# A change to a kernel

A Trainium2 kernel in raw Bass. Each change is traced through the code before it is run; then its result is given, and at the end why.

## The inputs

From the reference program:

~~~python
D_MODEL = 1024
BATCH = 1
SEQ = 1024
DEPTH = 1
CHUNK = 64
Q_BLOCK = 128
MEM_LEN = 256
POOL_WIDTH = D_MODEL
POOL_WINDOWS = (2, 4, 8, 16)
POOL_GROUPS = len(POOL_WINDOWS)
POOL_GROUP_DIM = POOL_WIDTH // POOL_GROUPS
DIFF_HEADS = 8
DIFF_HEAD_DIM = 64
DIFF_WIDTH = DIFF_HEADS * 2 * DIFF_HEAD_DIM
LAMBDA_INIT_BASE = 0.8
LAMBDA_INIT_AMP = 0.6
LAMBDA_INIT_RATE = 0.3
REL_BUCKETS = 32
REL_MAX_DIST = 128
CROSS_HEADS = 4
CROSS_HEAD_DIM = D_MODEL // CROSS_HEADS
D_FF = 4 * D_MODEL
IN_WIDTH = POOL_WIDTH + 3 * DIFF_WIDTH
EPS = 1e-6
NEG_INF = -1e30
kernel_name = "hybrid_pool_diffattn_gated_encoder"
_drawn_inputs = setup_inputs
def setup_inputs(seed: int = 0) -> dict:
    key = jax.random.key(seed)
    ks = jax.random.split(key, 32)
    f32 = jnp.float32
    def nrm(k, shape, fan_in):
        return jax.random.normal(k, shape, f32) * (fan_in ** -0.5)
    def gain(k, shape):
        return 1.0 + 0.05 * jax.random.normal(k, shape, f32)
    L = DEPTH
    return {
        "x": jax.random.normal(ks[0], (BATCH, SEQ, D_MODEL), f32),
        "mem": jax.random.normal(ks[1], (BATCH, MEM_LEN, D_MODEL), f32),
        "norm_mix_g": gain(ks[2], (L, D_MODEL)),
        "w_in": nrm(ks[3], (L, D_MODEL, IN_WIDTH), D_MODEL),
        "w_pool_group": nrm(ks[4], (L, POOL_GROUPS, POOL_GROUP_DIM, POOL_GROUP_DIM), POOL_GROUP_DIM),
        "pool_scale": gain(ks[5], (L, POOL_WIDTH)),
        "w_a_proj": nrm(ks[6], (L, POOL_WIDTH, D_MODEL), POOL_WIDTH),
        "lambda_q1": 0.1 * jax.random.normal(ks[7], (L, DIFF_HEAD_DIM), f32),
        "lambda_k1": 0.1 * jax.random.normal(ks[8], (L, DIFF_HEAD_DIM), f32),
        "lambda_q2": 0.1 * jax.random.normal(ks[9], (L, DIFF_HEAD_DIM), f32),
        "lambda_k2": 0.1 * jax.random.normal(ks[10], (L, DIFF_HEAD_DIM), f32),
        "subln_g": gain(ks[11], (L, 2 * DIFF_HEAD_DIM)),
        "rel_bias": 0.1 * jax.random.normal(ks[12], (REL_BUCKETS, DIFF_HEADS), f32),
        "w_b_proj": nrm(ks[13], (L, DIFF_WIDTH, D_MODEL), DIFF_WIDTH),
        "w_gate": nrm(ks[14], (L, D_MODEL, 2 * D_MODEL), D_MODEL),
        "b_gate": 0.01 * jax.random.normal(ks[15], (L, 2 * D_MODEL), f32),
        "w_out": nrm(ks[16], (L, D_MODEL, D_MODEL), D_MODEL),
        "norm_cross_g": gain(ks[17], (L, D_MODEL)),
        "norm_mem_g": gain(ks[18], (L, D_MODEL)),
        "w_cq": nrm(ks[19], (L, D_MODEL, D_MODEL), D_MODEL),
        "w_ckv": nrm(ks[20], (L, D_MODEL, 2 * D_MODEL), D_MODEL),
        "w_co": nrm(ks[21], (L, D_MODEL, D_MODEL), D_MODEL),
        "norm_mlp_g": gain(ks[22], (L, D_MODEL)),
        "w_ff1": nrm(ks[23], (L, D_MODEL, D_FF), D_MODEL),
        "w_ff2": nrm(ks[24], (L, D_FF, D_MODEL), D_FF),
        "final_norm_g": gain(ks[25], (D_MODEL,)),
    }
def setup_inputs(seed=0):
    import zlib
    import numpy as np
    out = dict(_drawn_inputs(seed))
    spreads = {}
    factors = {'lambda_k1': 200.0,
     'lambda_q2': 8.0,
     'lambda_k2': 8.0,
     'subln_g': 2.698,
     'b_gate': 8.0,
     'norm_cross_g': 8.0,
     'norm_mem_g': 8.0,
     'lambda_q1': 64.0,
     'norm_mlp_g': 6.488}
    for name, (base, spread) in spreads.items():
        noise = np.random.default_rng([zlib.crc32(name.encode()), seed]).standard_normal(out[name].shape)
        drawn = base * np.exp(spread * noise) if base else spread * noise
        out[name] = __import__('jax').numpy.asarray(drawn.astype(out[name].dtype))
    for name, factor in factors.items():
        out[name] = (out[name] * factor).astype(out[name].dtype)
    return out
~~~

## The kernel

This version passes the check below. Parts that the changes do not touch are left out, as marked.

~~~python
from contextlib import ExitStack
import concourse.bass as bass
from concourse import mybir
F32 = mybir.dt.float32
F32R = mybir.dt.float32r
ALU = mybir.AluOpType
ACT = mybir.ActivationFunctionType
AX = mybir.AxisListType
P = 128
S = 1024
D = 1024
KT = D // P
ST = S // P
HALF = 512
HEADS = 8
DH = 64
MEM = 256
CHEADS = 4
CDH = D // CHEADS
CSTEPS = CHEADS * ST // 2
CHUNKS = 4
GROUPS = 4
# ... lines 23 to 26 left out
BL = BW + P
ZP = 16
J_QKV = 0
J_MIXB = J_QKV + 3 * HEADS
J_U = J_MIXB + 2 * KT
J_GRP = J_U + KT
J_MIXA = J_GRP + 2
J_OUT = J_MIXA + 2 * KT
J_CQ = J_OUT + KT
J_CKV = J_CQ + KT
J_CO = J_CKV + 2 * KT
# ... lines 38 to 40 left out
H_U = 2 * J_U
H_GRP = 2 * J_GRP
H_MIXA = H_GRP + 16
H_OUT = H_MIXA + 4 * KT
H_CQ = H_OUT + 2 * KT
H_CKV = H_CQ + 2 * KT
# ... lines 47 to 50 left out
def build(nc, x, mem, norm_mix_g, w_in, w_pool_group, pool_scale, w_a_proj,
# ... lines 52 to 55 left out
    with ctx:
        origin = (nc.sbuf_base + 63) // 64 * 64
        sizes = {}
        def at(name, shape, dt, offset):
            n = 4
            for s in shape[1:]:
                n *= s
            sizes[name] = (offset, offset + n)
            return nc.alloc_sbuf_tensor_at(name, shape, dt, offset=origin + offset)
        K = 1024
        RX, RY, RR, RW, RL = 0, 64 * K, 128 * K, 160 * K, 184 * K
        XH = at("x_hi", [P, KT, S], F32R, RX)
        XL = at("x_lo", [P, KT, S], F32R, RX + 32 * K)
        YH = at("y_hi", [P, KT, S], F32R, RY)
        YL = at("y_lo", [P, KT, S], F32R, RY + 32 * K)
        XN = at("x_natural", [P, ST, D], F32, RR)
        O32 = at("attn_out", [P, HEADS, S], F32, RR)
        M32 = at("gated_sum", [P, KT, S], F32, RR)
        HT = at("residual", [P, KT, S], F32, RR)
        WR = at("w_raw", [P, 2, KT, P], F32, RW)
        WH = at("w_hi", [P, 2, KT, P], F32R, RW + 8 * K)
        WL = at("w_lo", [P, 2, KT, P], F32R, RW + 16 * K)
# ... lines 78 to 84 left out
        IDN = small("ident", [P, P])
        ONES = small("ones", [P, 8])
        CC = small("vectors", [P, 8 * KT + 1])
        GV = CC[:, 0:5 * KT].rearrange("p (i k) -> p i k", k=KT)
        PSC = CC[:, 5 * KT:6 * KT]
        BG = CC[:, 6 * KT:8 * KT]
        GSUB = small("subln", [P, 1])
        SS = small("sum_squares", [P, 8])
        VAR = small("variance", [P, 8])
        SQR = small("root", [P, 8])
        R8 = small("rstd", [P, 8])
        LAM = small("lambda_parts", [P, 8])
# ... lines 97 to 100 left out
        LFREE = o
        QA = at("q_stack", [P, 2, S], F32R, RY)
        KH = at("k_hi_twice", [P, 2, S], F32R, RY + 8 * K)
        KL = at("k_lo_twice", [P, 2, S], F32R, RY + 16 * K)
        ATH = at("probs_t_hi", [P, ST, 2 * P], F32R, RY + 24 * K)
# ... lines 106 to 109 left out
        VL = at("v_lo", [P, ST, P], F32R, LFREE + 8 * K)
        Q32 = at("q_full", [P, S], F32, LFREE)
        K32 = at("k_full", [P, S], F32, LFREE + 4 * K)
        VT = at("v_t", [P, S], F32, LFREE)
# ... lines 114 to 121 left out
        GF = at("first_gates", [P, 2, S], F32, LFREE)
        GT = at("gate_in", [P, 2, HALF], F32, LFREE)
        GS = at("gate", [P, 2, HALF], F32, LFREE + 4 * K)
        AT32 = at("gated_a", [P, 2, HALF], F32, LFREE + 8 * K)
        U32 = at("u_padded", [P, ZP + S], F32, LFREE)
# ... lines 127 to 133 stand in the diff
        CQ32 = at("cq_full", [P, 2, HALF], F32, LFREE)
        MN = at("mem_natural", [P, 2, D], F32, LFREE + 8 * K)
        MSQ = at("mem_squared", [P, D], F32, LFREE + 4 * K)
        MTH = at("mem_t_hi", [P, KT, MEM], F32R, RY)
        MTL = at("mem_t_lo", [P, KT, MEM], F32R, RY + 8 * K)
        CKH = at("ck_hi", [P, KT, MEM], F32R, RY + 16 * K)
        CKL = at("ck_lo", [P, KT, MEM], F32R, RY + 24 * K)
        CVH = at("cv_hi", [P, 2, D], F32R, RY + 32 * K)
        CVL = at("cv_lo", [P, 2, D], F32R, RY + 40 * K)
        CVT = at("cv_t", [P, KT, MEM], F32, RY + 50 * K)
        CP = at("cross_probs", [P, 2, 2 * MEM], F32, RY + 58 * K)
        PTH = at("cross_probs_t_hi", [P, 2, S], F32R, LFREE)
# ... lines 146 to 148 left out
        HG = at("h_gained", [P, KT, S], F32, RY)
# ... lines 150 to 152 left out
        row_scratch = nc.dram_tensor("row_scratch", (HEADS, BL), F32, kind="Internal").ap()
        bias_scratch = nc.dram_tensor("bias_scratch", (HEADS, P * (BL + 1)), F32, kind="Internal").ap()
        def bank(name, n=1):
            return ctx.enter_context(nc.psum_tensor(name, [P, n * 512], F32))
        G = [bank("half0"), bank("half1")]
        SC = bank("score_banks", 2)
# ... lines 159 to 164 stand in the diff
        w_loaded = [sem("w_loaded_even"), sem("w_loaded_odd")]
        w_hi_split = sem("w_hi_split")
        w_split = sem("w_split")
        half_done = sem("half_done")
        half_read = sem("half_read")
# ... lines 170 to 184 left out
        rstd_ready = sem("rstd_ready")
# ... lines 186 to 220 left out
        summed = sem("summed")
        pad_set = sem("pad_set")
        pool_step = sem("pool_step")
        pooled = sem("pooled")
# ... lines 225 to 231 stand in the diff
        acc_zeroed = sem("acc_zeroed")
        h_hi = sem("h_hi")
        h_sq = sem("h_sq")
        h_lo = sem("h_lo")
# ... lines 236 to 238 left out
        mem_loaded = sem("mem_loaded")
        mem_sq = sem("mem_sq")
        mem_scaled = sem("mem_scaled")
# ... lines 242 to 244 left out
        ck_hi = sem("ck_hi")
        cvt_ready = sem("cvt_ready")
        cv_hi = sem("cv_hi")
        cv_lo = sem("cv_lo")
# ... lines 249 to 261 left out
        e_sq = sem("e_sq")
        e_acc = sem("e_acc")
        e_gained = sem("e_gained")
        et_ready = sem("et_ready")
# ... lines 266 to 271 stand in the diff
            return w[:, c0:c0 + P].rearrange("(k p) n -> p k n", p=P)
        w_in_, w_gate_, w_out_, w_a_, w_b_ = w_in[0], w_gate[0], w_out[0], w_a_proj[0], w_b_proj[0]
        w_cq_, w_ckv_, w_co_, w1_, w2_ = w_cq[0], w_ckv[0], w_co[0], w_ff1[0], w_ff2[0]
        def pairs(p):
            return (ST - 1 - p) // 2 + 1
# ... lines 277 to 282 stand in the diff
            for t in range(4):
                sp.dma_start(XN[:, t, :], x_rows[t]).then_inc(x_loaded[t], 16)
            sp.dma_start(IDN[:], identity).then_inc(ident_loaded, 16)
            row = 0
# ... lines 287 to 291 left out
            sp.dma_start(WR[:, 0], cols(w_in_, D)).then_inc(w_loaded[0], 16)
            for t in range(4, ST):
                sp.dma_start(XN[:, t, :], x_rows[t]).then_inc(x_loaded[t], 16)
            sp.dma_start(WR[:, 1], cols(w_in_, 2 * D)).then_inc(w_loaded[1], 16)
# ... lines 296 to 301 left out
            def load_w(src, slot, t=None):
                if t is not None:
                    sp.wait_ge(w_split, t - 1)
# ... lines 305 to 309 left out
            src = row_scratch[0:1, 0:1]
# ... lines 311 to 315 left out
            def bias_view(h, p0, n, width):
                src = bias_scratch[h, P - 1 + BL * p0:P - 1 + BL * p0 + 1]
# ... lines 318 to 321 left out
            def head_loads(h, c, par):
                t = J_QKV + 3 * h
                src = row_scratch[bass.ds(h, 1), 0:1]
# ... lines 325 to 332 left out
                sp.dma_start(BT[64:128, 0:S], bias_at(h, 64, 64, S)).then_inc(bias_loaded, 16)
            def bias_at(h, p0, n, width):
                src = bias_scratch[bass.ds(h, 1), P - 1 + BL * p0:P - 1 + BL * p0 + 1]
# ... lines 336 to 340 left out
            def loop_loads(t0, n, views):
                with sp.Fori(0, n) as i:
                    for s_, v in enumerate(views(i)):
                        load_w(v, s_, t0 + 2 * i + s_)
            def c_at(w, c):
                return w[:, bass.ds(c, P)].rearrange("(k p) n -> p k n", p=P)
            for j in range(2):
                load_w(cols(w_gate_, D + j * P), j, J_MIXB + j)
            for j in range(2):
                load_w(cols(w_b_, j * P), j, J_MIXB + 2 + j)
# ... lines 351 to 362 stand in the diff
            x_cols = x[0].rearrange("(t p) d -> p t d", p=P)
            for j in range(2):
                load_w(cols(w_out_, j * P), j, J_OUT + j)
            for j in range(2):
                sp.wait_ge(summed, 2 * KT)
                sp.dma_start(XC[:, j], x_cols[:, :, j * P:(j + 1) * P]).then_inc(xcol_loaded[j], 16)
            with sp.Fori(1, KT // 2) as i:
                for j in range(2):
                    load_w(c_at(w_out_, i * 2 * P + j * P), j, J_OUT + 2 * i + j)
                    sp.wait_ge(half_done, H_OUT + 4 * i + 2 * j - 2)
                    sp.dma_start(XC[:, j], x_cols[:, :, bass.ds(i * 2 * P + j * P, P)]).then_inc(xcol_loaded[j], 16)
            loop_loads(J_CQ, KT // 2, lambda i: (c_at(w_cq_, i * 2 * P), c_at(w_cq_, i * 2 * P + P)))
            sp.wait_ge(rows_read, 2 * N_CROSS)
            for j in range(2):
                sp.dma_start(MN[:, j, :], mem[0, j * P:(j + 1) * P, :]).then_inc(mem_loaded, 16)
# ... lines 378 to 395 left out
        def _(pool):
            nc.gpsimd.memset(BT[:], 8 * NEG).then_inc(mask_set, 1)
            def split(slot, t, loaded, freed):
                pool.wait_ge(w_loaded[slot], loaded)
                if freed is not None:
                    pool.wait_ge(half_done, freed)
                own_wait(nc.gpsimd.tensor_scalar(WH[:, slot], WR[:, slot], 1.0, 1.0, ALU.mult,
                                                 ALU.mult), mask_set, 1).then_inc(w_hi_split, 1)
                pool.wait_ge(w_hi_split, t + 1)
                nc.gpsimd.tensor_tensor(WL[:, slot], WR[:, slot], WH[:, slot].bitcast(F32),
                                        ALU.subtract).then_inc(w_split, 1)
            def k_hi_copy(h):
                pool.wait_ge(w_split, 3 * h + 3)
                for m in range(2):
# ... lines 410 to 412 left out
                    own_wait(nc.gpsimd.tensor_scalar(KH[rr, m, :], KH[r, m, :].bitcast(F32), 1.0, 1.0, ALU.mult,
                                                     ALU.mult), mask_set, 1).then_inc(k_hi_copied, 1)
# ... lines 415 to 425 left out
            for t in range(3 * (HEADS - 1), 3 * HEADS):
                split(t % 2, t, 16 * (t // 2) + 16, 2 * t - 2)
            k_hi_copy(HEADS - 1)
            with pool.Fori(J_MIXB // 2, J_GRP // 2) as i:
                for j in range(2):
# ... lines 431 to 437 stand in the diff
                with pool.Fori(1, (t1 - t0) // 2) as i:
                    for j in range(2):
# ... lines 440 to 446 stand in the diff
            mm = nc.tensor.matmul
            def job_half(slot, hf, ah, al, ks=range(KT), ready=None, fresh=True):
                r = slice(hf * HALF, (hf + 1) * HALF)
                acc = G[hf][:, :]
                for k in ks:
                    if ready is not None:
                        ready(k)
                    mm(acc, WH[:, slot, k, :], ah[:, k, r], start=fresh and k == 0, stop=False)
                    mm(acc, WH[:, slot, k, :], al[:, k, r], start=False, stop=False)
                    ins = mm(acc, WL[:, slot, k, :], ah[:, k, r], start=False, stop=(k == KT - 1))
                if ks[-1] == KT - 1:
                    ins.then_inc(half_done, 1)
            def start_half(t, H):
                if t is not None:
                    pe.wait_ge(w_split, t + 1)
                if H is not None:
                    pe.wait_ge(half_read, H - 1)
            def job(slot, t, H, ah, al, ready=None):
                for hf in range(2):
                    start_half(t if hf == 0 else None, H + hf)
                    job_half(slot, hf, ah, al, ready=(lambda k, hf=hf: ready(hf, k)) if ready else None)
# ... lines 468 to 478 left out
            def x_transposes(hf, k):
# ... lines 480 to 482 left out
                for t in range(4):
# ... lines 484 to 486 left out
                    ins = nc.tensor.transpose(TB[n % 4][:, t * P:(t + 1) * P],
# ... lines 488 to 491 left out
            def rows(hf, bank=NB):
                for t in range(4):
                    ins = mm(bank[:, t * P:(t + 1) * P], R8[:, 4 * hf + t:4 * hf + t + 1].to_broadcast([P, P]),
                             IDN[:], start=True, stop=True)
                ins.then_inc(rows_ready, 1)
            def stats(sq, t0=0, n=ST):
                for t in range(n):
                    ins = mm(NB[:, t0 + t:t0 + t + 1], sq[:, t * P:(t + 1) * P], ONES[:, 0:1], start=True,
# ... lines 500 to 518 left out
            def v_transposes(h):
                pe.wait_ge(half_read, 6 * h + 6)
                pe.wait_ge(probs_t_read, 8 * h)
                for t in range(ST):
                    ins = nc.tensor.transpose(TP[:, t * P:(t + 1) * P], VT[:, t * P:(t + 1) * P], IDN[:])
                ins.then_inc(vt_ready, 1)
            def scores(h, p, m):
# ... lines 526 to 532 left out
                for c in range(0, kl, HALF):
                    w = min(HALF, kl - c)
                    mm(SC[:, c:c + w], QA[:, m, q * P:(q + 1) * P], KH[:, m, c:c + w], start=True, stop=False)
                    ins = mm(SC[:, c:c + w], QA[:, m, q * P:(q + 1) * P], KL[:, m, c:c + w],
                             start=False, stop=True)
                ins.then_inc(scores_ready, 1)
            def probs_t(h, p):
# ... lines 540 to 543 left out
                for t in range(2 * pairs(p)):
                    ins = nc.tensor.transpose(TP[:, t * P:(t + 1) * P], PM0[:, p % 3, t * P:(t + 1) * P], IDN[:])
                ins.then_inc(probs_t_ready, 1)
            def attend(h, g):
# ... lines 548 to 550 left out
                for t in range(nb):
                    mm(OP[:, 0:2 * P], VH[:, t, :], ATH[:, t, :], start=(t == 0), stop=False)
                    mm(OP[:, 0:2 * P], VH[:, t, :], ATL[:, t, :], start=False, stop=False)
                    ins = mm(OP[:, 0:2 * P], VL[:, t, :], ATH[:, t, :], start=False, stop=(t == nb - 1))
                ins.then_inc(out_ready, 1)
            def piece(par, h, i):
# ... lines 557 to 561 left out
                job_half(slot, hf, XH, XL, ks=[2 * kk, 2 * kk + 1])
            def head_norm(h, hf):
                if hf == 0:
                    pe.wait_ge(rstd_ready, h + 2)
                else:
# ... lines 567 to 573 stand in the diff
                    for _ in range(n):
                        if made < (24 if more else 16):
                            piece(par, h, made)
                            made += 1
                for p in range(ST):
# ... lines 579 to 616 left out
            job(0, J_MIXB + 2, H_MIXB + 4, YH, YL, ready=y_tile_ready)
            job(1, J_MIXB + 3, H_MIXB + 6, YH, YL)
            with pe.Fori(2, KT) as i:
                job(0, i * 2 + J_MIXB, i * 4 + H_MIXB, XH, XL)
                job(1, i * 2 + (J_MIXB + 1), i * 4 + (H_MIXB + 2), YH, YL)
            jobs(J_U, H_U, KT // 2, XH, XL)
            n = H_GRP
# ... lines 624 to 646 stand in the diff
            def out_job(slot, t, H, loaded, ready=None):
                for hf in range(2):
                    start_half(t if hf == 0 else None, H + hf)
                    if hf == 0:
                        pe.wait_ge(xcol_loaded[slot], loaded)
                    for t4 in range(4):
                        mm(G[hf][:, t4 * P:(t4 + 1) * P], XC[:, slot, 4 * hf + t4, :], IDN[:],
# ... lines 654 to 660 stand in the diff
                    out_job(j, i * 2 + (J_OUT + j), i * 4 + (H_OUT + 2 * j), i * 16 + 16)
            def normed_first_job(t, H, norm, rows0, ready, acc_count):
                start_half(t, H)
                job_half(0, 0, YH, YL, ready=lambda k: ready(0, k))
                pe.wait_ge(h_acc, acc_count)
# ... lines 666 to 668 left out
                pe.wait_ge(rstd_ready, norm)
# ... lines 670 to 672 left out
                rows(1)
            normed_first_job(J_CQ, H_CQ, N_CROSS, 2 * N_CROSS - 2, lambda hf, k: pe.wait_ge(h_lo, 2 * k + hf + 1),
                             2 * KT)
            job(1, J_CQ + 1, H_CQ + 2, YH, YL)
            with pe.Fori(1, KT // 2) as i:
# ... lines 678 to 684 stand in the diff
                for t in range(2):
                    ins = nc.tensor.transpose(TB[k % 4][:, t * P:(t + 1) * P], MN[:, t, k * P:(k + 1) * P], IDN[:])
                ins.then_inc(mt_ready, 1)
            def mem_job(slot, t, H, ready=None):
                start_half(t, H)
                for k in range(KT):
                    if ready:
                        ready(k)
                    acc = G[slot][:, 0:MEM]
                    mm(acc, WH[:, slot, k, :], MTH[:, k, :], start=(k == 0), stop=False)
                    mm(acc, WH[:, slot, k, :], MTL[:, k, :], start=False, stop=False)
                    ins = mm(acc, WL[:, slot, k, :], MTH[:, k, :], start=False, stop=(k == KT - 1))
# ... lines 697 to 715 stand in the diff
                    pe.wait_ge(cs_exp, 2 * s - 2)
                for qq in range(2):
                    q = 2 * j + qq
                    acc = SC[:, (s % 2) * HALF + qq * MEM:(s % 2) * HALF + (qq + 1) * MEM]
                    a = slice(q * P, (q + 1) * P)
                    for d in range(2):
                        kk = 2 * c + d
                        mm(acc, XH[:, kk, a], CKH[:, kk, :], start=(d == 0), stop=False)
                        mm(acc, XH[:, kk, a], CKL[:, kk, :], start=False, stop=False)
                        ins = mm(acc, XL[:, kk, a], CKH[:, kk, :], start=False, stop=(d == 1))
# ... lines 726 to 731 stand in the diff
                    for qq in range(2):
                        b = (s % 2) * HALF + t * MEM + qq * P
                        ins = nc.tensor.transpose(TP[:, b:b + P],
                                                  CP[:, s % 2, qq * MEM + t * P:qq * MEM + (t + 1) * P], IDN[:])
                ins.then_inc(cpt_ready, 1)
            def cross_out(v):
                c, hf, dt = v // 4, v // 2 % 2, v % 2
                pe.wait_ge(cpt_lo, 4 * c + 2 * hf + 2)
                pe.wait_ge(half_read, H_CA + v - 1)
                r = slice(hf * HALF, (hf + 1) * HALF)
                cc = slice((2 * c + dt) * P, (2 * c + dt + 1) * P)
                for t in range(2):
                    mm(G[v % 2][:, :], CVH[:, t, cc], PTH[:, t, r], start=(t == 0), stop=False)
                    mm(G[v % 2][:, :], CVH[:, t, cc], PTL[:, t, r], start=False, stop=False)
                    ins = mm(G[v % 2][:, :], CVL[:, t, cc], PTH[:, t, r], start=False, stop=(t == 1))
# ... lines 747 to 753 stand in the diff
                if 0 < s <= CSTEPS:
                    cross_probs_t(s - 1)
                if s >= 3:
                    cross_out(s - 3)
            jobs(J_CO, H_CO, KT // 2, XH, XL,
                 first=lambda hf, k: pe.wait_ge(half_read, H_CA + 4 * (k // 2) + 2 * hf + k % 2 + 1))
            normed_first_job(J_MLP, H_MLP, N_CROSS + 2, 2 * N_CROSS,
# ... lines 761 to 765 left out
            def down(c):
                t0 = J_MLP + KT
                h0 = H_MLP + 2 * KT
                job(0, c * 16 + t0, c * 32 + h0, XH, XL,
                    ready=lambda hf, k: pe.wait_ge(f_lo, c * 16 + (2 * k + hf + 1)))
# ... lines 771 to 785 left out
            for t in range(ST):
# ... lines 787 to 790 left out
                for k in range(KT):
                    ins = nc.tensor.transpose(b[:, k * P:(k + 1) * P], HG[:, k, t * P:(t + 1) * P], IDN[:])
                ins.then_inc(et_ready, 1)
        @block.scalar
        def _(act):
            A = nc.scalar.activation
            def root(norm):
                act.wait_ge(var_ready, norm)
                A(SQR[:], VAR[:], ACT.Sqrt).then_inc(root_ready, 1)
            for hf in range(2):
# ... lines 801 to 809 left out
                for k in range(KT):
                    act.wait_ge(xt_ready, 8 * hf + k + 1)
                    A(XH[:, k, hf * HALF:(hf + 1) * HALF], TB[k % 4], ACT.Copy,
                      scale=GV[:, 0, k:k + 1]).then_inc(xt_hi, 1)
# ... lines 814 to 878 left out
            for i in range(2):
                for hf in range(2):
                    act.wait_ge(half_read, H_MIXB + 2 * i + hf + 1)
                    g = GF[:, 1 - i, hf * HALF:(hf + 1) * HALF]
                    A(g, g, ACT.Sigmoid, bias=BG[:, KT + i:KT + i + 1]).then_inc(gate_done, 1)
            for hf in range(2):
                for k in range(KT):
# ... lines 886 to 888 left out
                    A(YH[:, k, hf * HALF:(hf + 1) * HALF], O32[:, k, hf * HALF:(hf + 1) * HALF],
                      ACT.Copy).then_inc(y_hi, 1)
            def gates(n, H, bias0):
                for hf in range(2):
                    act.wait_ge(half_read, H + hf + 1)
                    own_wait(A(GS[:, hf, :], GT[:, hf, :], ACT.Sigmoid, bias=BG[:, bass.ds(n + bias0, 1)]),
# ... lines 895 to 934 stand in the diff
                    nc.scalar.copy(CVH[:, t, r * HALF:(r + 1) * HALF],
                                   TP[:, t * HALF:(t + 1) * HALF]).then_inc(cv_hi, 1)
            def cross_probs_hi(s):
                c, j = divmod(s, 4)
                act.wait_ge(cpt_ready, s + 1)
                if c:
                    act.wait_ge(half_done, H_CA + 4 * (c - 1) + 2 * (j // 2) + 2)
                b = (s % 2) * HALF
                nc.scalar.copy(PTH[:, :, j * 2 * P:(j + 1) * 2 * P],
                               TP[:, b:b + HALF].rearrange("p (t c) -> p t c", t=2)).then_inc(cpt_hi, 1)
            for s in range(CSTEPS + 3):
                if 0 < s <= CSTEPS:
                    cross_probs_hi(s - 1)
                if s < CSTEPS:
# ... lines 949 to 951 left out
                    for qq in range(2):
                        b = (s % 2) * HALF + qq * MEM
                        A(CP[:, s % 2, qq * MEM:(qq + 1) * MEM], SC[:, b:b + MEM], ACT.Exp,
                          scale=CDH ** -0.5, bias=NM[:, s % 2, qq:qq + 1],
                          accum_out=LS[:, s % 2, qq:qq + 1]).then_inc(cs_exp, 1)
# ... lines 957 to 991 left out
        def _(dve):
            V = nc.vector
            steps = [0]
            def rstd(norm, src, count=None):
                V.tensor_scalar(VAR[:], src, 1.0 / count, EPS, ALU.mult, ALU.add).then_inc(var_ready, 1)
                dve.wait_ge(root_ready, norm)
                V.reciprocal(R8[:], SQR[:]).then_inc(rstd_ready, 1)
# ... lines 999 to 1037 left out
            def take(dst, hf, H):
                dve.wait_ge(half_done, H + hf + 1)
                V.tensor_tensor(dst, G[hf][:, :], RB[:, hf * HALF:(hf + 1) * HALF], ALU.mult).then_inc(half_read, 1)
# ... lines 1041 to 1182 left out
            def los(dst_h, dst_l, src, hi_sem, hi0, lo_sem):
                for hf in range(2):
                    for k in range(KT):
                        r = slice(hf * HALF, (hf + 1) * HALF)
                        dve.wait_ge(hi_sem, hi0 + 8 * hf + k + 1)
                        V.tensor_tensor(dst_l[:, k, r], src[:, k, r], dst_h[:, k, r].bitcast(F32),
                                        ALU.subtract).then_inc(lo_sem, 1)
            los(YH, YL, O32, y_hi, 0, y_lo)
            dve.wait_ge(y_lo, 2 * KT)
            for i in range(2):
                for hf in range(2):
                    n = 2 * i + hf
                    dve.wait_ge(gate_done, n + 1)
                    dve.wait_ge(half_done, H_MIXB + 4 + n + 1)
                    V.tensor_tensor(M32[:, i, hf * HALF:(hf + 1) * HALF], G[hf][:, :],
                                    GF[:, 1 - i, hf * HALF:(hf + 1) * HALF], ALU.mult).then_inc(half_read, 1)
            dve.wait_ge(half_read, H_MIXB + 8)
            with dve.Fori(2, KT) as i:
# ... lines 1201 to 1203 left out
                for hf in range(2):
                    dve.wait_ge(gate_done, i * 2 + hf + 1)
                    dve.wait_ge(half_done, i * 4 + (H_MIXB + 3 + hf))
                    V.tensor_tensor(M32[:, bass.ds(i, 1), hf * HALF:(hf + 1) * HALF], G[hf][:, :], GS[:, hf, :],
                                    ALU.mult).then_inc(half_read, 1)
            dve.wait_ge(half_read, H_U)
            for b in (U32, WA, WB):
# ... lines 1211 to 1221 stand in the diff
                    w = 1 << e
                    if stepn:
                        dve.wait_ge(pool_step, stepn)
                    V.tensor_tensor(dst[:, ZP:ZP + S], src[:, ZP:ZP + S], src[:, ZP - w:ZP + S - w],
                                    ALU.add).then_inc(pool_step, 1)
                    stepn += 1
                    src = dst
                w = 2 << g
                dve.wait_ge(pool_step, stepn)
# ... lines 1231 to 1263 stand in the diff
                    dve.wait_ge(half_done, i * 4 + (H_MIXA + 3 + hf))
                    dve.wait_ge(summed, i * 2 + hf)
# ... lines 1266 to 1273 stand in the diff
            def h_parts(i, n, hf, gain):
                r = slice(hf * HALF, (hf + 1) * HALF)
                dve.wait_ge(h_hi, i + 1)
                V.scalar_tensor_tensor(out=YL[:, n, r], in0=HT[:, n, r], scalar=GV[:, gain, n:n + 1],
                                       in1=YH[:, n, r].bitcast(F32), op0=ALU.mult,
                                       op1=ALU.subtract).then_inc(h_lo, 1)
# ... lines 1280 to 1282 left out
            for n in range(KT):
                for hf in range(2):
                    dve.wait_ge(half_done, H_OUT + 2 * n + hf + 1)
                    V.tensor_copy(HT[:, n, hf * HALF:(hf + 1) * HALF], G[hf][:, :]).then_inc(half_read, 1)
                    dve.wait_ge(half_read, H_OUT + 2 * n + hf + 1)
                    h_parts(2 * n + hf, n, hf, 1)
            dve.wait_ge(stats_ready, 2 * HEADS + 1)
            rstd(N_CROSS, NB[:, 0:8], D)
# ... lines 1291 to 1296 stand in the diff
                    take(CQ32[:, hf, :], hf, H_CQ + 2 * n)
                    dve.wait_ge(cq_hi, 2 * n + hf + 1)
# ... lines 1299 to 1321 stand in the diff
                    c = slice(r_ * HALF, (r_ + 1) * HALF)
                    V.tensor_tensor(CVL[:, t, c], TP[:, t * HALF:(t + 1) * HALF], CVH[:, t, c].bitcast(F32),
                                    ALU.subtract).then_inc(cv_lo, 1)
            def cross_max(s):
# ... lines 1326 to 1330 left out
                V.tensor_scalar(NM[:, s % 2, :], CMX[:, s % 2, :], -(CDH ** -0.5), None,
                                ALU.mult).then_inc(cs_neg, 1)
            def cross_norm(s):
# ... lines 1334 to 1336 left out
                for qq in range(2):
                    p = CP[:, s % 2, qq * MEM:(qq + 1) * MEM]
                    V.tensor_scalar(p, p, RL2[:, s % 2, qq:qq + 1], None, ALU.mult).then_inc(cp_ready, 1)
# ... lines 1340 to 1430 left out
N_CROSS = 2 + HEADS
def residual_static(act, A, nc, n, H, gain, c0, HT, YH, GV, SQ, half_read, h_hi, h_acc, h_sq):
    for hf in range(2):
# ... lines 1434 to 1463 left out
~~~

## The check

Each version is built for the chip and then run in the instruction-level simulator with its race detector on. The run must end, and the outputs must be finite and agree with the reference within bounds. A version can fail by a data race, a semaphore race, a deadlock, NaN or inf, wrong values, a read of memory that it has not written, or a refusal by the build. The simulator fills memory that was never written with NaN and refuses most reads of bytes that still belong to an earlier tile.

## Change 1, to the kernel above

~~~diff
--- before.py
+++ after.py
@@ -127,7 +127,6 @@
         WA = at("window_a", [P, ZP + S], F32, LFREE + 4 * K + 64)
         WB = at("window_b", [P, ZP + S], F32, LFREE + 8 * K + 128)
         PL = at("pooled", [P, S], F32, LFREE + 12 * K + 192)
-        YG = at("pool_mapped", [P, 2, S], F32, LFREE)
         XC = at("x_columns", [P, 2, ST, P], F32, LFREE)
         SQ = at("h_squared", [P, 2, HALF], F32, LFREE + 8 * K)
         ACC = at("sum_of_squares", [P, S], F32, LFREE + 12 * K)
@@ -159,6 +158,7 @@
         TP = bank("transpose_banks", 2)
         OP = bank("out_bank")
         NB = bank("stats_bank")
+        GB = [G[0][:, :], G[1][:, :], SC[:, 0:HALF], SC[:, HALF:S]]
         TB = [TP[:, 0:HALF], TP[:, HALF:S], SC[:, 0:HALF], SC[:, HALF:S]]
         def sem(name):
             return ctx.enter_context(nc.semaphore(name))
@@ -225,7 +225,6 @@
         pool_hi = sem("pool_hi")
         pool_lo = sem("pool_lo")
         yg_hi = sem("yg_hi")
-        yg_lo = sem("yg_lo")
         m_hi = sem("m_hi")
         m_lo = sem("m_lo")
         xcol_loaded = [sem("xcol_loaded_even"), sem("xcol_loaded_odd")]
@@ -266,6 +265,7 @@
         et_read = sem("et_read")
         et_read2 = sem("et_read2")
         out_stored = [sem("out_stored_even"), sem("out_stored_odd")]
+        GROUP_LOADS = 48
         N_VEC = 8
         N_CONST = 5
         def cols(w, c0):
@@ -277,6 +277,7 @@
         def block_scores(p, m):
             return PM0[:, p % 3, :] if m == 0 else PM1[:, p % 2, :]
         block = ctx.enter_context(nc.Block())
+        M_ORDER = [(hf, k) for hf in range(2) for k in range(KT - 1)] + [(0, KT - 1), (1, KT - 1)]
         @block.sync
         def _(sp):
             x_rows = x[0].rearrange("(t p) d -> t p d", p=P)
@@ -351,12 +352,12 @@
             with sp.Fori(2, KT) as i:
                 load_w(c_at(w_gate_, (i + KT) * P), 0, J_MIXB + 2 * i)
                 load_w(c_at(w_b_, i * P), 1, J_MIXB + 2 * i + 1)
-            loop_loads(J_U, KT // 2, lambda i: (c_at(w_in_, i * 2 * P), c_at(w_in_, i * 2 * P + P)))
+            loop_loads(J_U, KT // 2, lambda i: (c_at(w_in_, i * (-2 * P) + (D - P)), c_at(w_in_, i * (-2 * P) + (D - 2 * P))))
             for j in range(2):
                 sp.wait_ge(w_split, J_GRP + j - 1)
                 for gl in range(2):
                     for kt in range(2):
-                        src = w_pool_group[0, 2 * j + gl, kt * P:(kt + 1) * P, :]
+                        src = w_pool_group[0, GROUPS - 1 - 2 * j - gl, kt * P:(kt + 1) * P, :]
                         dst = WR[:, j, 4 * gl + 2 * kt:4 * gl + 2 * kt + 2, :].rearrange("p b n -> p (b n)")
                         sp.dma_start(dst, src).then_inc(w_loaded[j], 16)
             loop_loads(J_MIXA, KT, lambda i: (c_at(w_gate_, i * P), c_at(w_a_, i * P)))
@@ -431,7 +432,7 @@
                     split(j, 2 * i + j, 16 * i + 16, 4 * i + 2 * j - 2)
             for j in range(2):
                 split(j, J_GRP + j, 16 * (J_GRP // 2) + 64, H_GRP - 2 + 2 * j)
-            extra = 48
+            extra = GROUP_LOADS
             def splits(t0, t1, h0, per_job, first2):
                 for j in range(2):
                     split(j, t0 + j, 16 * (t0 // 2) + 16 + extra, first2[j])
@@ -440,7 +441,8 @@
                         split(j, t0 + 2 * i + j, i * 16 + (16 * (t0 // 2) + 16 + extra),
                               h0 + per_job * (2 * i + j - 1))
             splits(J_MIXA, J_CKV, H_MIXA, 2, (H_GRP + 8, H_GRP + 16))
-            splits(J_CKV, J_CO, H_CKV, 1, (H_CKV - 2, H_CKV))
+            for j in range(2):
+                split(j, J_CKV + j, 16 * (J_CKV // 2) + 16 + extra, H_CKV - 2 + 2 * j)
             splits(J_CO, J_END, H_CO, 2, (H_CKV + 2 * KT - 1, H_CKV + 2 * KT))
         @block.tensor
         def _(pe):
@@ -567,7 +569,7 @@
                     pe.wait_ge(rows_read, 2 * h + 3)
                 rows(hf)
             def head(h, par, first=False, more=True):
-                split = ((1, 2), (2, 1), (2, 1)) + ((1, 1),) * 4 + ((1, 0),) if more else ((1, 1),) * 6 + ((0, 0),) * 2
+                split = ((1, 2), (2, 1), (2, 1)) + ((1, 1),) * 3 + ((1, 0),) * 2 if more else ((1, 1),) * 6 + ((0, 0),) * 2
                 made = 0
                 def fill(n):
                     nonlocal made
@@ -624,23 +626,24 @@
             for j in range(2):
                 pe.wait_ge(w_split, J_GRP + j + 1)
                 for gl in range(2):
-                    g = 2 * j + gl
-                    pe.wait_ge(pool_lo, 2 * g + 2)
-                    for nt in range(2):
-                        for hf in range(2):
+                    g = GROUPS - 1 - 2 * j - gl
+                    pe.wait_ge(pool_lo, KT - 2 * g)
+                    for i in range(4):
+                        hf, nt = divmod(i, 2)
+                        if n < H_GRP + 2:
                             pe.wait_ge(half_read, n - 1)
-                            r = slice(hf * HALF, (hf + 1) * HALF)
-                            for kt in range(2):
-                                b = 4 * gl + 2 * kt + nt
-                                mm(G[hf][:, :], WH[:, j, b, :], YH[:, 2 * g + kt, r], start=(kt == 0), stop=False)
-                                mm(G[hf][:, :], WH[:, j, b, :], YL[:, 2 * g + kt, r], start=False, stop=False)
-                                ins = mm(G[hf][:, :], WL[:, j, b, :], YH[:, 2 * g + kt, r], start=False,
-                                         stop=(kt == 1))
-                            ins.then_inc(half_done, 1)
-                            n += 1
+                        elif n >= H_GRP + 4:
+                            pe.wait_ge(half_read, n - 3)
+                        r = slice(hf * HALF, (hf + 1) * HALF)
+                        for kt in range(2):
+                            b = 4 * gl + 2 * kt + nt
+                            mm(GB[i], WH[:, j, b, :], YH[:, 2 * g + kt, r], start=(kt == 0), stop=False)
+                            mm(GB[i], WH[:, j, b, :], YL[:, 2 * g + kt, r], start=False, stop=False)
+                            ins = mm(GB[i], WL[:, j, b, :], YH[:, 2 * g + kt, r], start=False, stop=(kt == 1))
+                        ins.then_inc(half_done, 1)
+                        n += 1
             job(0, J_MIXA, H_MIXA, XH, XL)
-            job(1, J_MIXA + 1, H_MIXA + 2, YH, YL,
-                ready=lambda hf, k: pe.wait_ge(yg_lo, k + 1))
+            job(1, J_MIXA + 1, H_MIXA + 2, YH, YL)
             with pe.Fori(1, KT) as i:
                 job(0, i * 2 + J_MIXA, i * 4 + H_MIXA, XH, XL)
                 job(1, i * 2 + (J_MIXA + 1), i * 4 + (H_MIXA + 2), YH, YL)
@@ -654,7 +657,7 @@
                            start=(t4 == 0), stop=False)
                     job_half(slot, hf, XH, XL, fresh=False,
                              ready=(lambda k, hf=hf: ready(hf, k)) if ready else None)
-            out_job(0, J_OUT, H_OUT, 16, ready=lambda hf, k: pe.wait_ge(m_lo, 8 * hf + k + 1))
+            out_job(0, J_OUT, H_OUT, 16, ready=lambda hf, k: pe.wait_ge(m_lo, M_ORDER.index((hf, k)) + 1))
             out_job(1, J_OUT + 1, H_OUT + 2, 16)
             with pe.Fori(1, KT // 2) as i:
                 for j in range(2):
@@ -678,7 +681,6 @@
                 for j in range(2):
                     job(j, i * 2 + (J_CQ + j), i * 4 + (H_CQ + 2 * j), YH, YL)
             pe.wait_ge(mem_scaled, 2)
-            pe.wait_ge(half_done, H_CKV)
             for k in range(KT):
                 if k >= 4:
                     pe.wait_ge(mt_lo, k - 3)
@@ -697,19 +699,23 @@
                 ins.then_inc(half_done, 1)
             mem_job(0, J_CKV, H_CKV, ready=lambda k: pe.wait_ge(mt_lo, k + 1))
             mem_job(1, J_CKV + 1, H_CKV + 1)
-            with pe.Fori(1, KT) as i:
+            def cv_transposes(r):
+                pe.wait_ge(half_read, H_CKV + KT + 4 * r + 4)
+                if r:
+                    pe.wait_ge(cv_lo, 2)
+                for k in range(4 * r, 4 * r + 4):
+                    for t in range(2):
+                        c = t * HALF + (k % 4) * P
+                        ins = nc.tensor.transpose(TP[:, c:c + P], CVT[:, k, t * P:(t + 1) * P], IDN[:])
+                ins.then_inc(cvt_ready, 1)
+            with pe.Fori(1, KT - 1) as i:
                 for j in range(2):
                     mem_job(j, i * 2 + (J_CKV + j), i * 2 + (H_CKV + j))
-            for k in range(KT):
-                if k == 0:
-                    pe.wait_ge(half_read, H_CKV + 2 * KT)
-                if k % 4 == 0 and k:
-                    pe.wait_ge(cv_lo, 2)
-                for t in range(2):
-                    c = t * HALF + (k % 4) * P
-                    ins = nc.tensor.transpose(TP[:, c:c + P], CVT[:, k, t * P:(t + 1) * P], IDN[:])
-                if k % 4 == 3:
-                    ins.then_inc(cvt_ready, 1)
+            for j in range(2):
+                mem_job(j, J_CO - 2 + j, H_CKV + 2 * KT - 2 + j)
+                if j == 0:
+                    cv_transposes(0)
+            cv_transposes(1)
             def cross_scores(s):
                 c, j = divmod(s, 4)
                 if s >= 2:
@@ -726,6 +732,8 @@
                 ins.then_inc(cs_ready, 1)
             def cross_probs_t(s):
                 pe.wait_ge(cp_ready, 2 * s + 2)
+                if s == 0:
+                    pe.wait_ge(cv_lo, 4)
                 if s >= 2:
                     pe.wait_ge(cpt_lo, s - 1)
                 for t in range(2):
@@ -747,7 +755,6 @@
                 ins.then_inc(half_done, 1)
             pe.wait_ge(half_read, H_CKV + KT)
             pe.wait_ge(cq_lo, 2 * KT)
-            pe.wait_ge(cv_lo, 4)
             for s in range(CSTEPS + 3):
                 if s < CSTEPS:
                     cross_scores(s)
@@ -895,40 +902,49 @@
                              x_sq, ST).then_inc(gate_done, 1)
             with act.Fori(2, KT) as i:
                 gates(i, i * 4 + H_MIXB, KT)
-            for k in range(KT):
-                act.wait_ge(pooled, k + 1)
+            for n, k in enumerate(reversed(range(KT))):
+                act.wait_ge(pooled, n + 1)
                 A(YH[:, k, :], PL[:], ACT.Copy).then_inc(pool_hi, 1)
-            for g in range(GROUPS):
-                act.wait_ge(half_read, H_GRP + 4 * g + 4)
-                for nt in range(2):
-                    A(YH[:, 2 * g + nt, :], YG[:, nt, :], ACT.Copy).then_inc(yg_hi, 1)
+            for n in range(4 * GROUPS):
+                g = GROUPS - 1 - n // 4
+                hf, nt = divmod(n % 4, 2)
+                act.wait_ge(half_done, H_GRP + (n | 1) + 1)
+                A(YH[:, 2 * g + nt, hf * HALF:(hf + 1) * HALF], GB[n % 4], ACT.Copy,
+                  scale=PSC[:, 2 * g + nt:2 * g + nt + 1]).then_inc(yg_hi, 1)
             with act.Fori(0, KT) as i:
                 gates(i, i * 4 + H_MIXA, 0)
-            for hf in range(2):
-                for k in range(KT):
-                    act.wait_ge(summed, 2 * KT)
-                    A(XH[:, k, hf * HALF:(hf + 1) * HALF], M32[:, k, hf * HALF:(hf + 1) * HALF],
-                      ACT.Copy).then_inc(m_hi, 1)
+            act.wait_ge(half_done, H_OUT - 2)
+            for hf, k in M_ORDER:
+                act.wait_ge(summed, 2 * k + hf + 1)
+                A(XH[:, k, hf * HALF:(hf + 1) * HALF], M32[:, k, hf * HALF:(hf + 1) * HALF],
+                  ACT.Copy).then_inc(m_hi, 1)
             for n in range(KT):
                 residual_static(act, A, nc, n, H_OUT + 2 * n, 1, 2 * n, HT, YH, GV, SQ, half_read, h_hi, h_acc, h_sq)
             root(N_CROSS)
             for n in range(KT):
+                if n == KT // 2:
+                    for t in range(2):
+                        act.wait_ge(mem_loaded, 32)
+                        if t:
+                            act.wait_ge(mem_sq, t)
+                        A(MSQ[:], MN[:, t, :], ACT.Square, accum_out=SS[:, t:t + 1]).then_inc(mem_sq, 1)
+                if n == KT // 2 + 1:
+                    root(N_CROSS + 1)
                 for hf in range(2):
                     act.wait_ge(half_read, H_CQ + 2 * n + hf + 1)
                     A(XH[:, n, hf * HALF:(hf + 1) * HALF], CQ32[:, hf, :], ACT.Copy).then_inc(cq_hi, 1)
-            for t in range(2):
-                act.wait_ge(mem_loaded, 32)
-                act.wait_ge(half_read, H_CKV)
-                if t:
-                    act.wait_ge(mem_sq, t)
-                A(MSQ[:], MN[:, t, :], ACT.Square, accum_out=SS[:, t:t + 1]).then_inc(mem_sq, 1)
-            root(N_CROSS + 1)
+            act.wait_ge(half_done, H_CKV)
             for k in range(KT):
                 act.wait_ge(mt_ready, k + 1)
                 A(MTH[:, k, :], TB[k % 4][:, 0:MEM], ACT.Copy, scale=GV[:, 2, k:k + 1]).then_inc(mt_hi, 1)
-            for k in range(KT):
+            for k in range(2 * KT):
                 act.wait_ge(half_done, H_CKV + k + 1)
-                A(CKH[:, k, :], G[k % 2][:, 0:MEM], ACT.Copy).then_inc(ck_hi, 1)
+                if k < 2 * KT - 2:
+                    t = J_CKV + k + 2
+                    act.wait_ge(w_loaded[t % 2], 16 * (t // 2) + 16 + GROUP_LOADS)
+                    A(WH[:, t % 2], WR[:, t % 2], ACT.Copy).then_inc(w_hi_split, 1)
+                if k < KT:
+                    A(CKH[:, k, :], G[k % 2][:, 0:MEM], ACT.Copy).then_inc(ck_hi, 1)
             for r in range(2):
                 act.wait_ge(cvt_ready, r + 1)
                 for t in range(2):
@@ -1211,11 +1227,11 @@
                 V.memset(b[:, 0:ZP], 0.0).then_inc(pad_set, 1)
             dve.wait_ge(pad_set, 3)
             stepn = 0
-            for k in range(KT):
+            for n, k in enumerate(reversed(range(KT))):
                 g = k // 2
                 for hf in range(2):
-                    take(U32[:, ZP + hf * HALF:ZP + (hf + 1) * HALF], hf, H_U + 2 * k)
-                dve.wait_ge(half_read, H_U + 2 * k + 2)
+                    take(U32[:, ZP + hf * HALF:ZP + (hf + 1) * HALF], hf, H_U + 2 * n)
+                dve.wait_ge(half_read, H_U + 2 * n + 2)
                 src = U32
                 for e in range(g + 1):
                     dst = (WA, WB)[e % 2]
@@ -1231,33 +1247,26 @@
                 V.tensor_tensor(src[:, ZP:ZP + 16], src[:, ZP:ZP + 16], FIX[:, g, :], ALU.mult).then_inc(pool_step, 1)
                 stepn += 1
                 dve.wait_ge(pool_step, stepn)
-                if k:
-                    dve.wait_ge(pool_lo, k)
+                if n:
+                    dve.wait_ge(pool_lo, n)
                 V.scalar_tensor_tensor(out=PL[:], in0=src[:, ZP:ZP + S], scalar=1.0 / w, in1=U32[:, ZP:ZP + S],
                                        op0=ALU.mult, op1=ALU.subtract).then_inc(pooled, 1)
-                dve.wait_ge(pool_hi, k + 1)
+                dve.wait_ge(pool_hi, n + 1)
                 V.tensor_tensor(YL[:, k, :], PL[:], YH[:, k, :].bitcast(F32), ALU.subtract).then_inc(pool_lo, 1)
             dve.wait_ge(pool_lo, KT)
-            n = H_GRP
-            for g in range(GROUPS):
-                if g:
-                    dve.wait_ge(yg_lo, 2 * g)
-                for nt in range(2):
-                    for hf in range(2):
-                        dve.wait_ge(half_done, n + 1)
-                        V.tensor_scalar(YG[:, nt, hf * HALF:(hf + 1) * HALF], G[hf][:, :],
-                                        PSC[:, 2 * g + nt:2 * g + nt + 1], None, ALU.mult).then_inc(half_read, 1)
-                        n += 1
-                for nt in range(2):
-                    k = 2 * g + nt
-                    dve.wait_ge(yg_hi, k + 1)
-                    V.tensor_tensor(YL[:, k, :], YG[:, nt, :], YH[:, k, :].bitcast(F32),
-                                    ALU.subtract).then_inc(yg_lo, 1)
-            dve.wait_ge(yg_lo, KT)
-            with dve.Fori(0, KT) as i:
+            for n in range(4 * GROUPS):
+                g = GROUPS - 1 - n // 4
+                hf, nt = divmod(n % 4, 2)
+                k, r = 2 * g + nt, slice(hf * HALF, (hf + 1) * HALF)
+                dve.wait_ge(yg_hi, n + 1)
+                V.scalar_tensor_tensor(out=YL[:, k, r], in0=GB[n % 4], scalar=PSC[:, k:k + 1],
+                                       in1=YH[:, k, r].bitcast(F32), op0=ALU.mult,
+                                       op1=ALU.subtract).then_inc(half_read, 1)
+            def take_gates(i):
                 for hf in range(2):
                     dve.wait_ge(gate_done, i * 2 + (2 * KT + hf))
                     take(GT[:, hf, :], hf, i * 4 + H_MIXA)
+            def add_gated(i):
                 for hf in range(2):
                     m_ = M32[:, bass.ds(i, 1), hf * HALF:(hf + 1) * HALF]
                     dve.wait_ge(gate_done, i * 2 + (2 * KT + hf + 1))
@@ -1266,8 +1275,20 @@
                     V.tensor_tensor(AT32[:, hf, :], G[hf][:, :], GS[:, hf, :], ALU.mult).then_inc(half_read, 1)
                     dve.wait_ge(half_read, i * 4 + (H_MIXA + 3 + hf))
                     V.tensor_tensor(m_, m_, AT32[:, hf, :], ALU.add).then_inc(summed, 1)
-            dve.wait_ge(summed, 2 * KT)
-            los(XH, XL, M32, m_hi, 0, m_lo)
+            def m_lo_part(n):
+                hf, k = M_ORDER[n]
+                r = slice(hf * HALF, (hf + 1) * HALF)
+                dve.wait_ge(m_hi, n + 1)
+                V.tensor_tensor(XL[:, k, r], M32[:, k, r], XH[:, k, r].bitcast(F32), ALU.subtract).then_inc(m_lo, 1)
+            with dve.Fori(0, KT - 1) as i:
+                take_gates(i)
+                add_gated(i)
+            take_gates(KT - 1)
+            for n in range(2 * KT - 2):
+                m_lo_part(n)
+            add_gated(KT - 1)
+            for n in range(2 * KT - 2, 2 * KT):
+                m_lo_part(n)
             V.memset(ACC[:], 0.0).then_inc(acc_zeroed, 1)
             dve.wait_ge(acc_zeroed, 1)
             dve.wait_ge(m_lo, 2 * KT)
@@ -1291,6 +1312,13 @@
             rows(N_CROSS)
             dve.wait_ge(rows_read, 2 * N_CROSS)
             for n in range(KT):
+                if n == KT // 2 + 1:
+                    dve.wait_ge(mem_sq, 2)
+                    rstd(N_CROSS + 1, SS[:], D)
+                    dve.wait_ge(rstd_ready, N_CROSS + 1)
+                    for t in range(2):
+                        V.tensor_scalar(MN[:, t, :], MN[:, t, :], R8[:, t:t + 1], None,
+                                        ALU.mult).then_inc(mem_scaled, 1)
                 for hf in range(2):
                     if n:
                         dve.wait_ge(cq_lo, 2 * n + hf - 1)
@@ -1299,23 +1327,24 @@
                     r = slice(hf * HALF, (hf + 1) * HALF)
                     V.tensor_tensor(XL[:, n, r], CQ32[:, hf, :], XH[:, n, r].bitcast(F32),
                                     ALU.subtract).then_inc(cq_lo, 1)
-            dve.wait_ge(mem_sq, 2)
-            rstd(N_CROSS + 1, SS[:], D)
-            dve.wait_ge(rstd_ready, N_CROSS + 1)
-            for t in range(2):
-                V.tensor_scalar(MN[:, t, :], MN[:, t, :], R8[:, t:t + 1], None, ALU.mult).then_inc(mem_scaled, 1)
             for k in range(KT):
                 dve.wait_ge(mt_hi, k + 1)
                 V.scalar_tensor_tensor(out=MTL[:, k, :], in0=TB[k % 4][:, 0:MEM], scalar=GV[:, 2, k:k + 1],
                                        in1=MTH[:, k, :].bitcast(F32), op0=ALU.mult,
                                        op1=ALU.subtract).then_inc(mt_lo, 1)
-            for k in range(KT):
-                dve.wait_ge(ck_hi, k + 1)
-                V.tensor_tensor(CKL[:, k, :], G[k % 2][:, 0:MEM], CKH[:, k, :].bitcast(F32),
-                                ALU.subtract).then_inc(half_read, 1)
-            for k in range(KT):
-                dve.wait_ge(half_done, H_CKV + KT + k + 1)
-                V.tensor_copy(CVT[:, k, :], G[k % 2][:, 0:MEM]).then_inc(half_read, 1)
+            for k in range(2 * KT):
+                if k >= KT:
+                    dve.wait_ge(half_done, H_CKV + k + 1)
+                    V.tensor_copy(CVT[:, k - KT, :], G[k % 2][:, 0:MEM]).then_inc(half_read, 1)
+                if k < 2 * KT - 2:
+                    t = J_CKV + k + 2
+                    dve.wait_ge(w_hi_split, t + 1)
+                    V.tensor_tensor(WL[:, t % 2], WR[:, t % 2], WH[:, t % 2].bitcast(F32),
+                                    ALU.subtract).then_inc(w_split, 1)
+                if k < KT:
+                    dve.wait_ge(ck_hi, k + 1)
+                    V.tensor_tensor(CKL[:, k, :], G[k % 2][:, 0:MEM], CKH[:, k, :].bitcast(F32),
+                                    ALU.subtract).then_inc(half_read, 1)
             for r_ in range(2):
                 for t in range(2):
                     dve.wait_ge(cv_hi, 2 * r_ + t + 1)
~~~

### Trace

1. The diff, hunk by hunk.
- YG goes (LFREE, 8 KiB). GB is added: banks G0, G1 and the two SC halves. yg_lo goes. GROUP_LOADS = 48 and M_ORDER are new.
- Sync: the U columns and pool groups load in descending order.
- Pool: the split of tiles J_CKV.. is cut to two.
- PE: head fill split; group jobs over four banks; m_lo waits by M_ORDER; `pe.wait_ge(half_done, H_CKV)` dropped; cv_transposes interleaved; the cv_lo 4 wait moved.
- ACT: reversed pooling, YH from GB, M_ORDER, mem squares inside the CQ loop, WH splits of CKV tiles.
- DVE: the matching halves, plus WL splits of CKV tiles.

2. Constants: J_MIXB=24, J_U=40, J_GRP=48, J_MIXA=50, J_OUT=66, J_CQ=74, J_CKV=82, J_CO=98. H_U=80, H_GRP=96, H_MIXA=112, H_OUT=144, H_CQ=160, H_CKV=176.

3. Do the reversed loads agree with their consumers? At i=0 the columns start at 896 and 768, so k=7 and 6; at i=3 they start at 128 and 0. DVE takes half H_U+2n for k=7-n. Group g=3-2j-gl matches `GROUPS - 1 - 2 * j - gl`. PE waits pool_lo 2, 4, 6, 8 for g=3..0. All agree.

4. Group banks. n=96 waits half_read 95 and n=97 waits 96, so both G banks are free. n=98 and 99 use SC, whose score readers are long past. n=100 waits half_read 97, the read of n=96 in the same bank; n=111 waits 108, the read of n=107. ACT n=0 waits half_done 98 through `(n | 1)`, so both nt of that hf have read YH before YH is overwritten. n=15 waits 112. DVE reads GB[n%4] only after yg_hi n+1, so it never reads the bank beside ACT. The scalar_tensor_tensor has one PSUM tensor input, which the Trainium skill's PSUM page permits.

5. Does J_MIXA+1 need the removed yg_lo? Its start waits half_read 113, more than the 112 of the group phase, whose DVE increments are the YL writes, each after yg_hi. YH and YL are complete.

6. M_ORDER. ACT waits half_done 142, the last XH job of MIXA, before it overwrites XH. Index 0 needs summed 1, index 13 (1,6) needs 14, index 14 needs 15, index 15 needs 16. DVE runs parts 0..13 between take_gates(7) and add_gated(7), which are produced by earlier trips; parts 14 and 15 follow. PE's k=7, hf=0 waits m_lo 15; hf=1 starts at 8 and ends at 16. There is no cycle.

7. Memory work inside CQ. MSQ is at LFREE+4K..8K, beside CQ32 at 0..4K and MN at 8K..16K: disjoint. Its old tenant XC was read by the OUT jobs before half_read 168. Could ACT at n=4 starve? MN is loaded after weight tile 81, which needs w_split 80, hence the split of tile 79, freed by job 77 (n=3). DVE and ACT have passed n=3 by then. At n=5 DVE waits mem_sq 2 and then root_ready; ACT waits var_ready. Both come. R8 was read by rows before rows_read 20.

8. `pe.wait_ge(half_done, H_CKV)` stood before the transposes whose `mt_ready` lets ACT write MTH, which lies over YH. ACT now has `act.wait_ge(half_done, H_CKV)` before its first MTH write, and MTL follows mt_hi. Closed.

9. CKV weights now have two writers. Pool does tiles 82 and 83, ACT and DVE 84..97, Pool again from 98. WH slot reuse is in order: ACT trip k waits half_done 177+k, the job of tile 82+k on the same slot. WL follows w_hi_split. The question is the counters, since w_hi_split and w_split are counted in tile order while three engines increment them.

10. First boundary. For tile 83 Pool issues WH with an increment, then `pool.wait_ge(w_hi_split, t + 1)`, that is 84. ACT trip 0 increments the same semaphore for tile 84. Its waits are half_done 177 and w_loaded[0] for tile 84. half_done 177 is mem_job 0, which needed w_split 83 (tile 82 only), mt_lo 8 and half_read 175. The load of tile 84 waits `w_split, t - 1` = 83, assuming load_w is used there as elsewhere (the call is left out). Neither wait depends on tile 83. So ACT's increment can take w_hi_split from 83 to 84 before Pool's own, and Pool's wait can be met by the wrong one; its subtract would then read an unfinished WH[:,1].

11. The same holds for w_split. DVE trip 0 waits w_hi_split 85, which needs the WH of 83 and 84 but not Pool's WL of 83. Its increment can make w_split 84, the value mem_job 1 awaits for `WL[:, 1]`. Nothing else in mem_job 1 waits for Pool.

12. Middle trip, k=6: ACT alone increments w_hi_split for tile 90 and DVE alone w_split, each in its own order. These close.

13. Last boundary. Pool's tile 98 waits half_done 191 (tile 96's job) and its load, gated at w_split 97. ACT's tile 97 waits half_done 190 and its own load. Nothing orders ACT's increment before Pool's, so DVE's wait for 98 on tile 97 can be met by Pool's tile 98. `mem_job(1, 97)` awaiting w_split 98 has the same doubt. This is a second instance of the fault in step 10.

14. Does timing hide it? Pool starts tile 83 about when tile 82 is ready, and mem_job 0 still needs eight pairs of transposes, so the usual run would probably order them and give right values. That is a duration, not an edge; the detector judges edges.

15. The rest. cv_transposes(0) waits half_read 188, CVT 0..3, before job 15; DVE trips 8..11 supply it without job 15. cv_transposes(1) waits 192 and cv_lo 2, after ACT's loop ends with half_done 192. TP's next writer, cross_probs_t(0), waits cv_lo 4. cross_scores uses SC only. No cycle appears. The head fill tuple drops from 18 pieces to 17 of 24; the lines that place the remainder are left out.

16. Weighing: group banks, M_ORDER, early mem norm and transposes close. The shared counters w_hi_split and w_split do not: waits at 84 and 98 can be met by increments of different engines that nothing orders. Deadlock and wrong values look unlikely in the simulated timing. The forecast is a semaphore race, first met at the tile 83/84 handover, with a pass possible only if the detector accepts the observed order.

Verdict before the run: it fails with a semaphore race (chance of passing: 27 in 100).

### Result

The version failed with a semaphore race.

~~~text
SemaphoreRace: Activation (I-6711) increments semaphore 102:w_hi_split from 84 to 85 and is not ordered after Pool (I-872)'s wait for it >= 84, which can be met by Pool (I-870) (incremented it to 84) and also by this update: on hardware the wait may pass after either.
~~~

## Trying a fix

Step 10 found this: I-870 and I-872 are Pool's tile 83 increment and wait for 84, I-6711 is ACT's tile 84 increment. Steps 11 and 13 name the twins. ACT must start after w_split 84, and Pool must start tile 98 after w_split 98.

~~~diff
--- before.py
+++ after.py
@@ -444,4 +444,5 @@
             for j in range(2):
                 split(j, J_CKV + j, 16 * (J_CKV // 2) + 16 + extra, H_CKV - 2 + 2 * j)
+            pool.wait_ge(w_split, J_CO)
             splits(J_CO, J_END, H_CO, 2, (H_CKV + 2 * KT - 1, H_CKV + 2 * KT))
         @block.tensor
@@ -942,4 +943,6 @@
                 if k < 2 * KT - 2:
                     t = J_CKV + k + 2
+                    if k == 0:
+                        act.wait_ge(w_split, t)
                     act.wait_ge(w_loaded[t % 2], 16 * (t // 2) + 16 + GROUP_LOADS)
                     A(WH[:, t % 2], WR[:, t % 2], ACT.Copy).then_inc(w_hi_split, 1)
~~~

Pool's WL of tile 83 follows its wait for 84, so ACT's first increment, and DVE's behind it, follow both. DVE's w_split 98 follows its wait for w_hi_split 98, so Pool's tile 98 follows both counters. Neither new wait needs a later tile, so no cycle appears. The main risk is another fault hidden behind the first, in the early memory norm, the interleaved transposes or the left-out lines; the traced edges there all close, which leaves a pass likely. Chance of passing: 85 in 100.

The patched version passed the check.

The run confirms that the two waits together satisfy the check; the patched version was not run on a chip, and neither wait was tried alone. The patch cures the fault. It gives up the overlap of ACT's `WH` of tile 84 with Pool's `WL` of tile 83, and of Pool's split of tile 98 with that of tile 97. Counters of their own for tiles 84 to 97 would be another place to mend.

## Why change 1 failed

For a wait for at least a count on a semaphore whose increments are all by 1, as here, an increment that the wait did not count is safe only when it is ordered after the wait, or after the increments that the wait counted. In the kernel before the change, as far as it is printed, Pool alone incremented both counters, in order.

By the code, the values on a chip could be wrong; no run on a chip is shown. An early ACT increment lets DVE pass `w_hi_split` 85 before Pool's subtract ends, and DVE's increment then makes `w_split` 84. `mem_job` 1 may then read an unfinished `WL[:, 1]`.

The trace in hindsight. The forecast was right, and steps 10 and 11 decided it. Step 10 took the tile 84 load from a left-out call, and step 4's SC readers "long past" and step 14's "probably order" were guesses. Step 7's "have passed n=3 by then" says too much: the split of tile 79 waits, beside its load, for `half_done` 168, which DVE's last `take` of n=3 also waits for. ACT does not starve at n=4 because that chain needs none of its later work. The message counts Pool's update first, so step 14's ordinary order occurred and the check still refused it. The doubt whether an observed order suffices is settled: it does not. Step 13's second instance is not in the message; the patched version orders it with `pool.wait_ge(w_split, J_CO)`. Step 11's `w_split` doubt is closed by the ACT wait.

To carry over. When part of a loop that counts tiles on one semaphore moves to another engine, check at each handover that the new engine's first increment cannot meet a wait meant for the old engine's last one, whichever engine holds that wait.
